# A change to a kernel

A Trainium2 kernel in raw Bass. Each change is traced through the code before it is run; then its result is given, and at the end why.

## The inputs

From the reference program:

~~~python
D_MODEL = 1024
BATCH = 1
SEQ = 512
DEPTH = 2
N_A_LAYERS = DEPTH // 2
N_B_LAYERS = DEPTH - N_A_LAYERS
PLE_DIM = 256
D_FF = 4 * D_MODEL
NORM_EPS = 1e-6
RWKV_HEAD = 64
RWKV_HEADS = D_MODEL // RWKV_HEAD
DECAY_LORA = max(32, int(round(D_MODEL ** 0.5 * 1.8 / 32)) * 32)
AAA_LORA = max(32, int(round(D_MODEL ** 0.5 * 1.8 / 32)) * 32)
GATE_LORA = max(32, int(round(0.6 * D_MODEL ** 0.8 / 32)) * 32)
GN_EPS = 64e-5
DIFF_HEAD = 64
DIFF_HEADS = D_MODEL // (2 * DIFF_HEAD)
DIFF_QK = DIFF_HEADS * 2 * DIFF_HEAD
DIFF_V = DIFF_HEADS * 2 * DIFF_HEAD
Q_BLOCK = 128
N_BUCKETS = 32
MAX_DIST = 128
kernel_name = "yoco_rwkv7_diffattn_hybrid"
_drawn_inputs = setup_inputs
def setup_inputs(seed: int = 0) -> dict:
    key = jax.random.key(seed)
    ks = iter(jax.random.split(key, 40))
    nrm = lambda shape, s: jax.random.normal(next(ks), shape, jnp.float32) * s
    uni = lambda shape, lo, hi: jax.random.uniform(next(ks), shape, jnp.float32, lo, hi)
    D, NA, NB = D_MODEL, N_A_LAYERS, N_B_LAYERS
    return {
        "x": nrm((BATCH, SEQ, D), 1.0),
        "p": nrm((DEPTH, BATCH, SEQ, PLE_DIM), 1.0),
        "norm_g": 1.0 + nrm((DEPTH, 3, D), 0.05),
        "mlp_w1": nrm((DEPTH, D, D_FF), D ** -0.5),
        "mlp_w2": nrm((DEPTH, D_FF, D), D_FF ** -0.5),
        "ple_w_up": nrm((DEPTH, PLE_DIM, D), PLE_DIM ** -0.5),
        "ple_w_gate": nrm((DEPTH, D, D), D ** -0.5),
        "rwkv_mix": uni((NA, 6, D), 0.0, 1.0),
        "rwkv_w_rkvo": nrm((NA, 4, D, D), D ** -0.5),
        "rwkv_w0": uni((NA, D), -4.0, 1.0),
        "rwkv_w1": nrm((NA, D, DECAY_LORA), D ** -0.5),
        "rwkv_w2": nrm((NA, DECAY_LORA, D), 0.5 * DECAY_LORA ** -0.5),
        "rwkv_a0": nrm((NA, D), 0.1),
        "rwkv_a1": nrm((NA, D, AAA_LORA), D ** -0.5),
        "rwkv_a2": nrm((NA, AAA_LORA, D), AAA_LORA ** -0.5),
        "rwkv_g1": nrm((NA, D, GATE_LORA), D ** -0.5),
        "rwkv_g2": nrm((NA, GATE_LORA, D), GATE_LORA ** -0.5),
        "rwkv_k_k": 0.85 + nrm((NA, D), 0.05),
        "rwkv_k_a": 1.0 + nrm((NA, D), 0.05),
        "rwkv_r_k": nrm((NA, RWKV_HEADS, RWKV_HEAD), 0.1),
        "rwkv_ln_w": 1.0 + nrm((NA, D), 0.05),
        "rwkv_ln_b": nrm((NA, D), 0.02),
        "kv_norm_g": 1.0 + nrm((D,), 0.05),
        "w_k_shared": nrm((D, DIFF_QK), D ** -0.5),
        "w_v_shared": nrm((D, DIFF_V), D ** -0.5),
        "k_norm_g": 1.0 + nrm((DIFF_HEAD,), 0.05),
        "diff_w_q": nrm((NB, D, DIFF_QK), D ** -0.5),
        "diff_q_norm_g": 1.0 + nrm((NB, DIFF_HEAD), 0.05),
        "diff_lam": nrm((NB, 4, DIFF_HEAD), 0.1),
        "diff_subln_g": 1.0 + nrm((NB, 2 * DIFF_HEAD), 0.05),
        "diff_w_o": nrm((NB, DIFF_V, D), DIFF_V ** -0.5),
        "rel_bias": nrm((N_BUCKETS, DIFF_HEADS), 0.5),
    }
def setup_inputs(seed=0):
    import zlib
    import numpy as np
    out = dict(_drawn_inputs(seed))
    spreads = {}
    factors = {'rwkv_w1': 2.931,
     'rwkv_w2': 2.918,
     'rwkv_a0': 2.71,
     'rwkv_k_k': 4.864,
     'rwkv_ln_b': 4.792,
     'kv_norm_g': 2.918,
     'k_norm_g': 5.953,
     'diff_q_norm_g': 5.622,
     'diff_lam': 7.351,
     'diff_subln_g': 3.316}
    for name, (base, spread) in spreads.items():
        noise = np.random.default_rng([zlib.crc32(name.encode()), seed]).standard_normal(out[name].shape)
        drawn = base * np.exp(spread * noise) if base else spread * noise
        out[name] = __import__('jax').numpy.asarray(drawn.astype(out[name].dtype))
    for name, factor in factors.items():
        out[name] = (out[name] * factor).astype(out[name].dtype)
    return out
~~~

## The kernel

This version passes the check below. Parts that the changes do not touch are left out, as marked.

~~~python
import math
from contextlib import ExitStack
import numpy as np
import concourse.bass as bass
from concourse import mybir
F32 = mybir.dt.float32
F32R = mybir.dt.float32r
ALU = mybir.AluOpType
ACT = mybir.ActivationFunctionType
AX = mybir.AxisListType
P = 128
D = 1024
S = 512
CT = D // P
TT = S // P
FF = 4 * D
PLE = 256
HD = 64
CH = 64
QUAD = 4
NQ = CT * S // (CH * QUAD)
BL = 32
HALF = NQ // 2
BUCKETS, MAX_DIST = 32, 128
LAMBDA_INIT = 0.8 - 0.6 * math.exp(-0.3)
KAPPA = math.exp(-0.5)
# ... lines 27 to 29 left out
 V_W0, V_A0, V_KK, V_KA, V_LNW, V_LNB, V_RK) = range(20)
NV = 20
MIX_R, MIX_W, MIX_K, MIX_V, MIX_A, MIX_G = range(6)
# ... lines 33 to 41 left out
C_END = C_SEG + S
# ... lines 43 to 79 left out
class Link:
# ... lines 81 to 86 left out
        self.eng.wait_ge(self.sem, self.n)
# ... lines 88 to 100 stand in the diff
          rwkv_w2, rwkv_a0, rwkv_a1, rwkv_a2, rwkv_g1, rwkv_g2, rwkv_k_k, rwkv_k_a, rwkv_r_k, rwkv_ln_w,
          rwkv_ln_b, kv_norm_g, w_k_shared, w_v_shared, k_norm_g, diff_w_q, diff_q_norm_g, diff_lam,
          diff_subln_g, diff_w_o, rel_bias, consts, out):
    bias_rows = nc.dram_tensor("bias_rows", [8, 640], F32, kind="Internal").ap()
    ctx = ExitStack()
    with ctx:
# ... lines 107 to 109 left out
        def at(name, offset, shape, dtype=F32):
            size = int(np.prod(shape[1:])) * 4
            assert offset + size <= slab_bytes, (name, offset, size)
            return nc.alloc_sbuf_tensor_at(name, shape, dtype, offset=base + offset)
        W_RAW, W_HI, W_LO, XH, XL, XX = 0, 16384, 32768, 49152, 65536, 81920
        ST, HIDH, HIDL, RSTD, TMP, CST = 98816, 180736, 186880, 193024, 195072, 203264
        wraw = at("wraw", W_RAW, [P, 2, 2048])
        whi = at("whi", W_HI, [P, 2, 2048], F32R)
        wlo = at("wlo", W_LO, [P, 2, 2048], F32R)
        xh = at("xh", XH, [P, CT, S], F32R)
        xl = at("xl", XL, [P, CT, S], F32R)
# ... lines 121 to 130 stand in the diff
        cst = at("cst", CST, [P, C_END])
        PV = at("PV", CST + 4 * C_END, [P, CT, NV])
        small = at("small", CST + 4 * C_END + 4 * CT * NV, [P, 224])
        x_ss, x_rms = small[:, 4:8], small[:, 112:116]
        hv = small[:, 0:4]
        omka = small[:, 12:20]
# ... lines 137 to 140 left out
        lamw = small[:, 108:112]
        subg = small[:, 160:161]
        qk_gain = small[:, 161:162]
        one_col = small[:, 184:217]
        St = at("St", ST, [P, 5, CT, S])
        LW, R_, K_, A_, V_ = range(5)
# ... lines 147 to 153 left out
        prep_a = at("prep_a", HIDH, [P, S])
        prep_b = at("prep_b", HIDL, [P, S])
# ... lines 156 to 181 left out
        KT = at("KT", ST, [P, CT, S])
# ... lines 183 to 196 left out
        pb = [ctx.enter_context(nc.psum_tensor(f"pb{i}", [P, S], F32)) for i in range(8)]
# ... lines 198 to 203 left out
        dg_a = cst[:, None, C_DGA:C_DGA + BL].to_broadcast([P, NB, BL])
# ... lines 205 to 211 stand in the diff
            x_unit kv_mm kv_ev bt_mm bt_ev lo_ev vz0 vz1 vb0 vb1 ks_mm ll_ev x5_mm xb_ev t5_mm tt_ev
# ... lines 213 to 224 left out
        def vec(c, v):
            return PV[:, c, v:v + 1]
        def block_rows(w, m2):
            return w.rearrange("(k p) n -> p k n", p=P)[:, :, bass.ds(m2 * 256, 256)]
# ... lines 229 to 251 left out
            return tmp[:, 2 + i % 2, :] if i < 14 else q_last[i - 14][:, :]
# ... lines 253 to 259 stand in the diff
                sp.dma_start(xtok[:, t, :], x[0, t * P:(t + 1) * P, :]).then_inc(s.x_in[t], 16)
            raw = (s.raw0, s.raw1)
            def slot_free(n):
                sp.wait_ge(s.w_lo, n - 1)
            def load(n, par, parts):
                for dst, src in parts:
                    sp.dma_start(dst, src).then_inc(raw[par], 16)
            r0 = wraw[:, 0, :]
            r1 = wraw[:, 1, :]
            def cols(r, w, k=CT):
                return r[:, 0:k * w].rearrange("p (k n) -> p k n", n=w)
            w1v = rwkv_w1[0].rearrange("(k p) n -> p k n", p=P)
# ... lines 272 to 281 stand in the diff
                        sp.wait_ge(s.w_lo, n0 + 2 * i + h - 1)
                        v = block_rows(w, 2 * i + h)
                        for q in range(2):
                            sp.dma_start(cols(wraw[:, (n0 + h) % 2, :], 256)[:, 4 * q:4 * q + 4, :],
                                         v[:, 4 * q:4 * q + 4, :]).then_inc(raw[(n0 + h) % 2], 16)
            def mlp(layer, n0):
                for half in range(2):
# ... lines 289 to 297 left out
                    with sp.Fori(0, 4) as i:
                        for h in range(2):
                            sp.wait_ge(s.w_lo, m0 + 2 * i + h - 1)
                            rows = mlp_w2[layer][half * 2048 + h * 1024:half * 2048 + (h + 1) * 1024, :]
                            v = block_rows(rows, i)
                            for q in range(2):
                                sp.dma_start(cols(wraw[:, (m0 + h) % 2, :], 256)[:, 4 * q:4 * q + 4, :],
                                             v[:, 4 * q:4 * q + 4, :]).then_inc(raw[(m0 + h) % 2], 16)
                    if half == 0:
                        sp.wait_ge(s.hid_rdy, 32 * layer + 16)
                        sp.dma_start(ptok[:, :, :], p[layer, 0].rearrange("(t p) d -> p t d", p=P)).then_inc(s.p_in, 16)
            def up(layer, n):
                slot_free(n)
# ... lines 311 to 317 stand in the diff
            sp.dma_start(gn_c[:, :], consts[:, C_CEN:C_HOT]).then_inc(s.gnc_in, 16)
            for k in range(2):
                sp.wait_ge(s.y_mm[k], HALF)
            for t in range(TT):
                sp.dma_start(xtok2[:, t, :], x[0, t * P:(t + 1) * P, :]).then_inc(s.x2_in, 16)
# ... lines 323 to 350 left out
        def _(pool):
# ... lines 352 to 360 left out
            def low(n, par, rng, first):
                pool.wait_ge(s.w_hi, n + 1)
                if not first:
                    pool.wait_ge(s.pe_step, 8 * (n - 1))
                if rng.stop == 2048:
                    front = slice(0, 1024)
                    pool.tensor_tensor(wlo[:, par, front], wraw[:, par, front], whi[:, par, front].bitcast(F32),
                                       ALU.subtract)
# ... lines 369 to 389 stand in the diff
            def even_blocks(q):
# ... lines 391 to 438 left out
        def _(pe):
            mm = pe.matmul
            def three(o, n, w, xs, first, last):
                (wh, wl), (ah, al) = w, xs
                mm(o, wh, ah, start=first, stop=False)
                mm(o, wh, al, start=False, stop=False)
                return mm(o, wl, ah, start=False, stop=last)
            def wslice(par, c0):
                return whi[:, par, c0:c0 + P], wlo[:, par, c0:c0 + P]
            def xs(k):
                return xh[:, k, :], xl[:, k, :]
            pe.wait_ge(s.cst_in, 16)
            def input_turn(c, t):
                return mm(pb[c][:, t * P:(t + 1) * P], xtok[:, t, c * P:(c + 1) * P], rstd[:, t * P:(t + 1) * P],
# ... lines 453 to 468 stand in the diff
            ins.then_inc(s.x_tr, 1)
# ... lines 470 to 478 left out
            def shared_total_two():
                for m in range(2):
# ... lines 481 to 487 stand in the diff
                        pe.wait_ge(s.x_ready, x_base + k + 1)
# ... lines 489 to 523 stand in the diff
                    j = c % 4
                    mm(pb[4 + c // 4][32 * j:32 * j + 32, :], bones[:, 0:P:4], tmp[:, c % 2, :], start=True, stop=True)\
                        .then_inc(s.kk_ps, 1)
                return f
            def kk_spread(c):
                def f():
                    pe.wait_ge(s.kk_rs, 1 + c // 4)
                    if c >= 3:
                        pe.wait_ge(s.kn, KB_BEFORE[c])
                    r = slice(32 * (c % 4), 32 * (c % 4) + 32)
                    mm(pb[KB_BANK[c]][:, :], ex2[r, :], rstd[r, :], start=True, stop=True).then_inc(s.kb_ps, 1)
                return f
            def b_score(q):
                def f():
                    c0, t = units_of(q)
# ... lines 539 to 559 left out
            def two_scores(q):
                def f():
                    b_score(q)()
                    b_score(q + 1)()
                return f
            def kk_two(c):
                def f():
# ... lines 567 to 588 stand in the diff
# ... lines 589 to 603 left out
            def k_score(q, u):
                c0, t = units_of(q)
# ... lines 606 to 1095 left out
        def _(act):
            A = act.activation
            raw = (s.raw0, s.raw1)
# ... lines 1099 to 1101 left out
            for dst, src in ((vrows[0:6, :], norm_g.rearrange("a b n -> (a b) n")), (vrows[6:7, :], row(kv_norm_g)),
                             (vrows[7:13, :], rwkv_mix[0]), (vrows[13:14, :], rwkv_w0), (vrows[14:15, :], rwkv_a0),
# ... lines 1104 to 1111 stand in the diff
                if free is not None:
                    act.wait_ge(s.pe_step, free + k + 1)
                if gain is None:
                    A(xh[:, k, :], src, ACT.Copy).then_inc(s.x_hi, 1)
                else:
                    A(xh[:, k, :], src, ACT.Copy, scale=gain).then_inc(s.x_hi, 1)
# ... lines 1118 to 1122 left out
            for t in range(TT):
                act.wait_ge(s.x_in[t], 16)
                if t >= 2:
                    act.wait_ge(s.x_sq, t - 1)
                A(tmp[:, 2 * (t % 2):2 * (t % 2) + 2, :].rearrange("p a b -> p (a b)"), xtok[:, t, :], ACT.Square,
                  accum_out=x_ss[:, t:t + 1]).then_inc(s.x_sq, 1)
# ... lines 1129 to 1194 stand in the diff
                    act.wait_ge(s.kb_ps, 4)
                A(rstd[:, :], pb[4 + i][:, :], ACT.Sqrt, bias=eps_0).then_inc(s.kk_rt, 1)
            def decays(c):
                act.wait_ge(s.g_cum, 16)
                act.wait_ge(s.dec, 8)
                if 2 <= c < 6:
                    act.wait_ge(s.prep, c - 1)
                A(inverse_decay(c), St[:, R_, c, :], ACT.Exp, scale=KAPPA).then_inc(s.exps, 1)
                A(gC[:, c * 8:(c + 1) * 8], St[:, R_, c, CH - 1:S:CH], ACT.Exp, scale=-KAPPA).then_inc(s.exps, 1)
                act.wait_ge(s.exps, 3 * c + 2)
                A(St[:, R_, c, :], St[:, R_, c, :], ACT.Exp, scale=-KAPPA).then_inc(s.exps, 1)
            def raw_scores(q):
# ... lines 1207 to 1258 stand in the diff
                return t[:, :, :].rearrange("p u t -> p (u t)")
# ... lines 1260 to 1313 left out
            def square(c):
                if c == 0:
                    for x in range(2):
                        act.wait_ge(s.y_ev[x], NQ)
                    A(small[0:1, 180:181], small[0:1, 84:85], ACT.Sqrt)
                if c >= 4:
                    act.wait_ge(s.gn_ps, 1)
                A(y_square[c % 4], St[:, LW, c, :], ACT.Square).then_inc(s.gn_sq, 1)
# ... lines 1322 to 1361 left out
            def square(c, slot, src_sem, src_count):
                i = squares[0]
                squares[0] += 1
                act.wait_ge(src_sem, src_count)
                if i >= 2 and i not in (PE_SUMS, PE_SUMS + 1):
                    act.wait_ge(s.acc, added(i) if slot == 2 else added(i - 1))
                A(tmp[:, slot, :], X[:, c, 0:S], ACT.Square).then_inc(s.sq_rdy, 1)
# ... lines 1369 to 1544 left out
        def _(dve):
            link = Link(dve, s.vec_link)
            tt, stt, ts = dve.tensor_tensor, dve.scalar_tensor_tensor, dve.tensor_scalar
            dve.memset(eps_n, NORM_EPS).then_inc(s.vec_link, 1)
            dve.memset(eps_g, GN_EPS).then_inc(s.vec_link, 1)
            link.n = 2
# ... lines 1551 to 1582 stand in the diff
                for k in range(ahead):
                    mixed(k)
# ... lines 1585 to 1592 stand in the diff
                if z.stop:
# ... lines 1594 to 1601 stand in the diff
                for m, mix in ((0, MIX_W), (1, MIX_A)):
# ... lines 1603 to 1659 stand in the diff
                dve.reciprocal(rstd[:, :], rstd[:, :]).then_inc(s.kk_rs, 1)
            def prep(c):
                lw, k, a = (St[:, kind, c, :] for kind in (LW, K_, A_))
# ... lines 1663 to 1681 left out
            def r_tiles(b):
                dve.wait_ge(s.pe_step, 8 * (N_R + b + 1))
                for m in range(2):
                    c = 2 * b + m
                    dve.wait_ge(s.exps, 3 * c + 3)
# ... lines 1687 to 1693 stand in the diff
# ... lines 1694 to 1698 left out
# ... lines 1699 to 1705 stand in the diff
                prep(c)
            dve.wait_ge(s.prep, 8)
            dve.wait_ge(s.vec_link, link.n)
# ... lines 1709 to 2081 left out
~~~

## The check

Each version is built for the chip and then run in the instruction-level simulator with its race detector on. The run must end, and the outputs must be finite and agree with the reference within bounds. A version can fail by a data race, a semaphore race, a deadlock, NaN or inf, wrong values, a read of memory that it has not written, or a refusal by the build. The simulator fills memory that was never written with NaN and refuses most reads of bytes that still belong to an earlier tile.

## Change 1, to the kernel above

~~~diff
--- before.py
+++ after.py
@@ -88,13 +88,13 @@
     def __call__(self, ins):
         self.mark(ins)
         self.wait()
-N_W1, N_A1, N_G1, N_WA2, N_K, N_R, N_V, N_G2, N_WO = 0, 1, 2, 3, 4, 8, 12, 16, 17
+N_OLD, N_NEW, N_K0, N_K1, N_G1, N_WA2, N_K2, N_K3, N_R, N_V, N_G2, N_WO = 0, 1, 2, 3, 4, 5, 6, 7, 8, 12, 16, 17
 L_MLP = (21, 74)
 N_KS, N_VS, N_Q, N_DO = 58, 62, 66, 70
 N_ALL = 111
-X_W, X_A, X_G, X_K, X_R, X_V, X_Y, X_M0, X_P0, X_KV, X_Q, X_O, X_M1, X_P1 = (8 * i for i in range(14))
+X_H, X_K, X_G, X_R, X_V, X_Y, X_M0, X_P0, X_KV, X_Q, X_O, X_M1, X_P1 = (8 * i for i in range(13))
 PE_SUMS = 22
-DX_POOL = 5
+H_ACT, H_DVE = (0, 1, 3, 5, 7), (2, 4, 6)
 def added(i):
     return i if i <= PE_SUMS else max(PE_SUMS, i - 2)
 def trunk(nc, x, p, norm_g, mlp_w1, mlp_w2, ple_w_up, ple_w_gate, rwkv_mix, rwkv_w_rkvo, rwkv_w0, rwkv_w1,
@@ -121,10 +121,13 @@
         X = at("X", XX, [P, CT, S + 4])
         lora_h = at("lora_h", HIDH, [P, 3, S], F32R)
         lora_l = at("lora_l", HIDL, [P, 3, S], F32R)
-        rate_h = at("rate_h", ST + 2 * 16384 + 4 * 2048, [P, S], F32R)
-        rate_l = at("rate_l", ST + 2 * 16384 + 5 * 2048, [P, S], F32R)
-        wa_raw = at("wa_raw", ST + 16384 + 6 * 2048, [P, 1024])
-        wa_h = at("wa_h", ST + 2 * 16384 + 2 * 2048, [P, 1024], F32R)
+        lora_f = at("lora_f", HIDL, [P, 3, S])
+        hh = at("hh", ST, [P, CT, S + 4], F32R)
+        hl = at("hl", ST + 16512, [P, CT, S + 4], F32R)
+        rate_h = at("rate_h", ST + 3 * 16384 + 6 * 2048, [P, S], F32R)
+        rate_l = at("rate_l", ST + 3 * 16384 + 7 * 2048, [P, S], F32R)
+        wa_raw = at("wa_raw", ST + 3 * 16384 + 4 * 2048, [P, 1024])
+        wa_h = at("wa_h", ST + 2 * 16384 + 4 * 2048, [P, 1024], F32R)
         wa_l = at("wa_l", ST + 2 * 16384 + 6 * 2048, [P, 1024], F32R)
         rstd = at("rstd", RSTD, [P, S])
         tmp = at("tmp", TMP, [P, 4, S])
@@ -205,7 +208,7 @@
         dg_b = cst[:, None, C_DGB:C_DGB + BL].to_broadcast([P, NB, BL])
         tri_r = cst[:, None, C_TRS + CH:C_TRS + 2 * CH].to_broadcast([P, QUAD, CH])
         names = """gnc_in raw0 raw1 w_hi w_lo pe_step cst_in cst2_in x_in0 x_in1 x_in2 x_in3 rows_in hrows_in x2_in p_in lam_in hot_in
-            rel_in bvec_out strip_in out_st x_tr x_sq x_rt x_rs x_dg dx par_tr par_ev small_set gains lam_s lam_e
+            rel_in bvec_out strip_in out_st x_tr x_sq x_rt x_rs x_dg dx par_tr par_ev small_set edge_set w_sub gains lam_s lam_e
             h_ready h_act wa_in x_edge mix_b x_hi x_ready dx_v acc norm_ps norm_rt dense_a dense_v act_link vec_link pool_link
             w_mix lora_hi lora_rdy g_cum dec exps kk_sq kk_ps kk_rt kk_rs kb_ps kn prep
             bs_mm nl_raw nl_mask inv_ld inv_lk inv_d tdg
@@ -253,7 +256,9 @@
         def inverse_decay(c):
             return (prep_a, prep_b)[c % 2][:, :] if c < 6 else St[:, V_, c, :]
         def mix_place(i, k):
-            return k % 4 if i != 4 else 2 + k % 2
+            return 2 + k % 2 if i == 3 else k % 4
+        def h_made(k):
+            return (s.h_act, H_ACT.index(k) + 1) if k in H_ACT else (s.h_ready, H_DVE.index(k) + 1)
         @block.sync
         def _(sp):
             for t in range(TT):
@@ -272,10 +277,23 @@
             a1v = rwkv_a1[0].rearrange("(k p) n -> p k n", p=P)
             g1v = rwkv_g1[0].rearrange("(k p) n -> p k n", p=P)
             load(0, 0, [(cols(r0, P)[:, :, 0:64], w1v), (cols(r0, P)[:, :, 64:128], a1v)])
-            load(2, 1, [(cols(r1, 256)[:, :, 0:128], g1v[:, :, 0:128]),
-                        (cols(r1, 256)[:, :, 128:256], g1v[:, :, 32:160])])
+            def quarter(w, m2, par):
+                for q in range(2):
+                    sp.dma_start(cols(wraw[:, par, :], 256)[:, 4 * q:4 * q + 4, :],
+                                 block_rows(w, m2)[:, 4 * q:4 * q + 4, :]).then_inc(raw[par], 16)
+            key_w = rwkv_w_rkvo[0, 1]
+            quarter(key_w, 0, 1)
             sp.dma_start(wa_raw[0:64, :], rwkv_w2[0]).then_inc(s.wa_in, 16)
             sp.dma_start(wa_raw[64:128, :], rwkv_a2[0]).then_inc(s.wa_in, 16)
+            sp.wait_ge(s.w_lo, N_NEW + 1)
+            quarter(key_w, 1, 0)
+            sp.wait_ge(s.w_lo, N_K0 + 1)
+            load(N_G1, 1, [(cols(r1, 256)[:, :, 0:128], g1v[:, :, 0:128]),
+                           (cols(r1, 256)[:, :, 128:256], g1v[:, :, 32:160])])
+            sp.wait_ge(s.w_lo, N_K1 + 1)
+            quarter(key_w, 2, 0)
+            sp.wait_ge(s.w_lo, N_G1 + 1)
+            quarter(key_w, 3, 1)
             def square(w, n0):
                 with sp.Fori(0, 2) as i:
                     for h in range(2):
@@ -311,7 +329,6 @@
                 v = ple_w_up[layer].rearrange("(k p) n -> p k n", p=P)
                 dst = cols(wraw[:, n % 2, :], 1024, 2)
                 load(n, n % 2, [(dst[:, k:k + 1, :], v[:, k:k + 1, :]) for k in range(2)])
-            square(rwkv_w_rkvo[0, 1], N_K)
             square(rwkv_w_rkvo[0, 0], N_R)
             square(rwkv_w_rkvo[0, 2], N_V)
             sp.wait_ge(s.bt_mm, HALF // 2)
@@ -369,21 +386,23 @@
                     rng = slice(1024, 2048)
                 pool.tensor_tensor(wlo[:, par, rng], wraw[:, par, rng], whi[:, par, rng].bitcast(F32),
                                    ALU.subtract).then_inc(s.w_lo, 1)
-            low(0, 0, slice(0, 1024), True)
-            for k in range(DX_POOL):
-                pool.wait_ge(s.h_act if k % 2 else s.h_ready, k // 2 + 1)
-                if k == 0:
-                    pool.wait_ge(s.x_edge, 1)
+            pool.wait_ge(s.w_mix, 2)
+            pool.tensor_tensor(wraw[:, 0, 0:1024], wraw[:, 0, 0:1024], wraw[:, 0, 1024:2048], ALU.subtract).then_inc(s.w_sub, 1)
+            pool.wait_ge(s.x_edge, 1)
+            for k in range(CT):
+                pool.wait_ge(*h_made(k))
                 pool.tensor_tensor(St[:, V_, k, :], X[:, k, 3:3 + S], X[:, k, 4:4 + S], ALU.subtract).then_inc(s.dx, 1)
             def lows(n0, n1):
                 assert (n1 - n0) % 2 == 0
                 with pool.Fori(0, (n1 - n0) // 2) as i:
                     for h in range(2):
                         low(n0 + 2 * i + h, (n0 + h) % 2, slice(0, 2048), False)
-            pool.wait_ge(s.w_lo, N_K + 1)
-            pool.wait_ge(s.pe_step, 24)
-            low(N_K + 1, 1, slice(0, 2048), True)
-            lows(N_K + 2, N_V + 4)
+            pool.wait_ge(s.w_lo, N_WA2 + 1)
+            pool.wait_ge(s.pe_step, 8 * (N_K1 + 1))
+            low(N_K2, 0, slice(0, 2048), True)
+            pool.wait_ge(s.pe_step, 8 * (N_G1 + 1))
+            low(N_K3, 1, slice(0, 2048), True)
+            lows(N_R, N_V + 4)
             link = Link(pool, s.pool_link)
             pool.wait_ge(s.pe_step, 8 * N_G2)
             pool.tensor_copy(Xc[:, :, BL:CH], cst[:, None, C_QUAR:C_QUAR + BL].to_broadcast([P, QUAD, BL])).then_inc(s.x_unit, 1)
@@ -453,16 +472,16 @@
                           start=True, stop=True)
             for t in range(TT):
                 pe.wait_ge(s.x_dg, t + 1)
-                if t == 2:
+                for c in range(CT - 1):
+                    ins = input_turn(c, t)
+                    if t == TT - 1:
+                        ins.then_inc(s.x_tr, 1)
+                if t == TT - 2:
                     pe.wait_ge(s.rows_in, 160)
                     for k in range(CT):
                         pe.transpose(pb[7][:, k * NV:(k + 1) * NV], vrows[:, k * P:(k + 1) * P], ident[0:NV, 0:NV])
                     pe.wait_ge(s.hrows_in, 80)
                     pe.transpose(pb[7][:, CT * NV:CT * NV + 3], hrows[:, :], ident[0:3, 0:3]).then_inc(s.par_tr, 1)
-                for c in range(CT - 1):
-                    ins = input_turn(c, t)
-                    if t == TT - 1:
-                        ins.then_inc(s.x_tr, 1)
             pe.wait_ge(s.par_ev, 2)
             for t in range(TT):
                 ins = input_turn(CT - 1, t)
@@ -481,7 +500,7 @@
                     pe.wait_ge(s.sq_rdy, PE_SUMS + m + 1)
                     ins = mm(pb[4][:, :], ones, tmp[:, m, :], start=False, stop=m == 1)
                 ins.then_inc(s.norm_ps, 1)
-            def dense_block(n, par, pair, width=2, x_base=None, hook=None, rows=None):
+            def dense_block(n, par, pair, width=2, x_base=None, hook=None, src=xs):
                 pe.wait_ge(s.w_lo, n + 1)
                 for k in range(CT):
                     if x_base is not None:
@@ -489,35 +508,27 @@
                     if hook and k in hook:
                         hook[k]()
                     for m in range(width):
-                        ins = three(pb[2 * pair + m][:, :], n, wslice(par, k * P * width + m * P), xs(k),
+                        ins = three(pb[2 * pair + m][:, :], n, wslice(par, k * P * width + m * P), src(k),
                                     k == 0, k == CT - 1)
                     ins.then_inc(s.pe_step, 1)
-            pe.wait_ge(s.h_ready, 2)
-            pe.wait_ge(s.x_ready, 3)
-            for n, x_base in ((N_W1, X_W), (N_A1, X_A)):
+            def h_and_prev(c0):
+                return lambda k: (hh[:, k, c0:c0 + S], hl[:, k, c0:c0 + S])
+            pe.wait_ge(*h_made(0))
+            for n, c0 in ((N_OLD, 3), (N_NEW, 4)):
                 pe.wait_ge(s.w_lo, n + 1)
                 for k in range(CT):
-                    pe.wait_ge(s.x_ready, x_base + k + 1)
-                    three(pb[2][:, :], n, wslice(0, 1024 * n + k * P), xs(k), n == N_W1 and k == 0, n == N_A1 and k == CT - 1)\
-                        .then_inc(s.pe_step, 1)
-            pe.wait_ge(s.h_act, 1)
-            dense_block(2, 1, 0, 2, X_G)
-            pe.wait_ge(s.w_lo, 4)
-            pe.wait_ge(s.lora_rdy, 4)
-            for g in range(8):
-                if g == 0:
-                    pe.wait_ge(s.dense_a, 2)
-                elif g == 1:
-                    pe.wait_ge(s.dense_a, 4)
-                else:
-                    pe.wait_ge(s.dense_a, 4 + 2 * (g - 1))
-                pair = 1 - g % 2
-                low_rank = (lora_h[:, 0, :], lora_l[:, 0, :]) if g < 4 else (rate_h[:, :], rate_l[:, :])
-                for m in range(2):
-                    c = (2 * g + m) % 8
-                    w = (wa_h[:, c * P:(c + 1) * P], wa_l[:, c * P:(c + 1) * P])
-                    ins = three(pb[2 * pair + m][:, :], 3, w, low_rank, True, True)
-                ins.then_inc(s.pe_step, 1)
+                    pe.wait_ge(s.x_ready, X_H + k + 1)
+                    three(pb[0][:, :], n, wslice(0, 1024 * (1 - n) + k * P), h_and_prev(c0)(k), n == N_OLD and k == 0,
+                          n == N_NEW and k == CT - 1).then_inc(s.pe_step, 1)
+            for k in (4, 5):
+                pe.wait_ge(*h_made(k))
+            dense_block(N_K0, 1, 2, 2, X_K)
+            for k in (2, 3):
+                pe.wait_ge(*h_made(k))
+            dense_block(N_K1, 0, 1)
+            pe.wait_ge(s.dense_a, 2)
+            pe.wait_ge(*h_made(1))
+            dense_block(N_G1, 1, 0, 2, X_G, None, h_and_prev(4))
             def kk_total(c):
                 def f():
                     pe.wait_ge(s.kk_sq, c + 1)
@@ -567,22 +578,35 @@
                     kk_spread(c)()
                     kk_spread(c + 1)()
                 return f
-            hooks = {1: {3: kk_total(0), 4: kk_total(1)}, 2: {3: kk_total(2), 4: kk_total(3)},
-                     3: {3: kk_total(4), 4: kk_total(5)}, 4: {4: kk_total(6), 5: kk_total(7), 6: kk_spread(0), 7: kk_two(1)},
-                     5: {5: kk_spread(3)}, 8: {7: kk_spread(4)},
-                     9: {1: two_scores(0), 2: kk_spread(5), 3: two_scores(2), 4: kk_spread(6), 5: two_scores(4),
-                         6: kk_spread(7), 7: two_scores(6)}, 11: {5: two_scores(8)}}
-            for t in range(12):
+            pe.wait_ge(s.w_lo, N_WA2 + 1)
+            pe.wait_ge(s.lora_rdy, 4)
+            for g in range(8):
+                pe.wait_ge(s.dense_a, 6 + 2 * g)
+                if g in (4, 5):
+                    kk_total(g - 4)()
+                pair = 1 - g % 2
+                low_rank = (lora_h[:, 0, :], lora_l[:, 0, :]) if g < 4 else (rate_h[:, :], rate_l[:, :])
+                for m in range(2):
+                    c = (2 * g + m) % 8
+                    w = (wa_h[:, c * P:(c + 1) * P], wa_l[:, c * P:(c + 1) * P])
+                    ins = three(pb[2 * pair + m][:, :], N_WA2, w, low_rank, True, True)
+                ins.then_inc(s.pe_step, 1)
+            pe.wait_ge(s.dense_a, 22)
+            dense_block(N_K2, 0, 1, 2, None, {5: kk_total(2), 6: kk_total(3)})
+            pe.wait_ge(s.dense_a, 24)
+            dense_block(N_K3, 1, 0)
+            hooks = {0: {2: kk_total(4), 3: kk_total(5), 6: kk_total(6), 7: kk_total(7)},
+                     1: {1: kk_spread(0), 2: kk_two(1), 6: kk_spread(3)}, 4: {7: kk_spread(4)},
+                     5: {1: two_scores(0), 2: kk_spread(5), 3: two_scores(2), 5: two_scores(4), 6: kk_spread(6), 7: two_scores(6)},
+                     6: {2: kk_spread(7)}, 7: {5: two_scores(8)}}
+            for t in range(8):
                 if t < 2:
-                    pe.wait_ge(s.dense_a, 18 + 2 * t)
+                    pe.wait_ge(s.dense_a, 26 + 2 * t)
                 elif t < 6:
-                    pe.wait_ge(s.dense_a, 20 + 2 * (t - 1))
-                elif t < 10:
-                    pe.wait_ge(s.dense_v, 2 * (t - 5))
+                    pe.wait_ge(s.dense_v, 2 * (t - 1))
                 else:
-                    pe.wait_ge(s.dense_a, 28 + 2 * (t - 9))
-                dense_block(N_K + t, t % 2, 1 - t % 2, 2, {0: X_K, 4: X_R, 8: X_V}.get(t),
-                            hooks.get(t))
+                    pe.wait_ge(s.dense_a, 28 + 2 * (t - 5))
+                dense_block(N_R + t, t % 2, 1 - t % 2, 2, {0: X_R, 4: X_V}.get(t), hooks.get(t))
             pe.wait_ge(s.prep, CT)
             pe.wait_ge(s.dense_v, 8)
             def unit(h):
@@ -1104,8 +1128,8 @@
                              (vrows[15:16, :], rwkv_k_k), (vrows[16:17, :], rwkv_k_a), (vrows[17:18, :], rwkv_ln_w),
                              (vrows[18:19, :], rwkv_ln_b), (vrows[19:20, :], rwkv_r_k.rearrange("o h n -> o (h n)"))):
                 act.dma_start(dst, src).then_inc(s.rows_in, 16)
-            def high(n, par, steps=None):
-                act.wait_ge(raw[par], 16 * (n - par))
+            def high(n, par, steps=None, loads=None):
+                act.wait_ge(raw[par], 16 * (n - par) if loads is None else loads)
                 act.wait_ge(s.pe_step, 8 * (n - 1) if steps is None else steps)
                 A(whi[:, par, :], wraw[:, par, :], ACT.Copy).then_inc(s.w_hi, 1)
             def split_high(k, src, gain, free):
@@ -1129,66 +1153,90 @@
                 act.wait_ge(s.x_sq, t + 1)
                 A(x_rms[:, t:t + 1], x_ss[:, t:t + 1], ACT.Sqrt, bias=eps_n, scale=1.0 / D).then_inc(s.x_rt, 1)
             act.wait_ge(s.par_ev, 1)
-            for c in range(CT):
+            def h_high(c):
                 act.wait_ge(s.x_tr, c + 1)
-                A(xh[:, c, :], pb[c][:, :], ACT.Copy, scale=vec(c, V_N00)).then_inc(s.x_hi, 1)
-                if c % 2:
-                    A(X[:, c, 4:4 + S], pb[c][:, :], ACT.Copy, scale=vec(c, V_N00)).then_inc(s.h_act, 1)
-                if c == 1:
-                    act.wait_ge(s.raw0, 32)
-                    A(whi[:, 0, 0:1024], wraw[:, 0, 0:1024], ACT.Copy).then_inc(s.w_hi, 1)
+                A(hh[:, c, 4:4 + S], pb[c][:, :], ACT.Copy, scale=vec(c, V_N00)).then_inc(s.x_hi, 1)
+            def h_copy(c):
+                act.wait_ge(s.x_ready, X_H + c + 1)
+                A(X[:, c, 4:4 + S], pb[c][:, :], ACT.Copy, scale=vec(c, V_N00)).then_inc(s.h_act, 1)
+            h_high(0)
+            h_high(1)
             act.wait_ge(s.w_mix, 2)
             A(whi[:, 0, 1024:2048], wraw[:, 0, 1024:2048], ACT.Copy).then_inc(s.w_hi, 1)
-            for k in range(CT):
-                act.wait_ge(s.dx, k + 1 if k < DX_POOL else DX_POOL)
-                if k >= DX_POOL:
-                    act.wait_ge(s.dx_v, k - DX_POOL + 1)
-                split_high(k, St[:, V_, k, :], None, 0)
-                if k == 3:
-                    act.wait_ge(s.raw1, 32)
-                    A(whi[:, 1, :], wraw[:, 1, :], ACT.Copy).then_inc(s.w_hi, 1)
-            act.wait_ge(s.wa_in, 32)
-            A(wa_h[:, :], wa_raw[:, :], ACT.Copy).then_inc(s.w_hi, 1)
-            def mix_high(i, k, free):
-                act.wait_ge(s.mix_b, 8 * (i - 2) + k + 1)
-                split_high(k, tmp[:, mix_place(i, k), :], None, free)
+            h_copy(0)
+            for c in range(2, CT):
+                h_high(c)
+            act.wait_ge(s.w_sub, 1)
+            A(whi[:, 0, 0:1024], wraw[:, 0, 0:1024], ACT.Copy).then_inc(s.w_hi, 1)
+            h_copy(1)
+            h_copy(3)
+            high(N_K0, 1, 0, 32)
+            h_copy(5)
+            h_copy(7)
+            def mix_high(i, k, free, dst=xh[:, :, :]):
+                act.wait_ge(s.mix_b, 8 * (i - 1) + k + 1)
+                if free is not None:
+                    act.wait_ge(s.pe_step, free + k + 1)
+                A(dst[:, k, :], tmp[:, mix_place(i, k), :], ACT.Copy).then_inc(s.x_hi, 1)
             def mixes(i, free):
                 for k in range(CT):
                     mix_high(i, k, free)
-            mixes(2, 8 * 1)
+            def key_taken(b, n):
+                act.wait_ge(s.pe_step, 8 * (n + 1))
+                for m in range(2):
+                    A(St[:, K_, 2 * b + m, :], pb[(4, 2, 2, 0)[b] + m][:, :], ACT.Copy).then_inc(s.dense_a, 1)
+            def kk_square(c):
+                if c >= 2:
+                    act.wait_ge(s.kk_ps, c - 1)
+                else:
+                    act.wait_ge(s.x_ready, X_G + CT)
+                act.wait_ge(s.dense_a, (2, 2, 2, 2, 20, 20, 20, 20)[c] + c + 1)
+                A(tmp[:, c % 2, :], St[:, K_, c, :], ACT.Square, scale=vec(c, V_KK)).then_inc(s.kk_sq, 1)
+            for k in range(CT):
+                mix_high(1, k, None)
+                if k == 4:
+                    high(N_K1, 0, 16, 64)
             act.wait_ge(s.pe_step, 16)
-            A(rstd[0:64, :], pb[2][0:64, :], ACT.Tanh).then_inc(s.dense_a, 1)
-            A(rstd[64:128, :], pb[2][64:128, :], ACT.Copy).then_inc(s.dense_a, 1)
-            act.wait_ge(s.dense_a, 2)
-            for dst, r, z in ((lora_h[:, 0, :], slice(0, 64), slice(64, 128)), (rate_h[:, :], slice(64, 128), slice(0, 64))):
-                A(dst[r], rstd[r, :], ACT.Copy).then_inc(s.lora_hi, 1)
-                A(dst[z], rstd[z, :], ACT.Copy, scale=0.0).then_inc(s.lora_hi, 1)
-            act.wait_ge(s.pe_step, 24)
+            A(rstd[0:64, :], pb[0][0:64, :], ACT.Tanh).then_inc(s.dense_a, 1)
+            A(rstd[64:128, :], pb[0][64:128, :], ACT.Copy).then_inc(s.dense_a, 1)
+            for k in range(CT):
+                if k == 2:
+                    high(N_G1, 1, 24, 64)
+                if k == 5:
+                    act.wait_ge(s.dense_a, 2)
+                    for dst, r, z in ((lora_h[:, 0, :], slice(0, 64), slice(64, 128)), (rate_h[:, :], slice(64, 128), slice(0, 64))):
+                        A(dst[r], rstd[r, :], ACT.Copy).then_inc(s.lora_hi, 1)
+                        A(dst[z], rstd[z, :], ACT.Copy, scale=0.0).then_inc(s.lora_hi, 1)
+                mix_high(2, k, None, hh[:, :, 4:4 + S])
+            key_taken(0, N_K0)
+            kk_square(0)
+            kk_square(1)
+            act.wait_ge(s.wa_in, 32)
+            A(wa_h[:, :], wa_raw[:, :], ACT.Copy).then_inc(s.w_hi, 1)
+            key_taken(1, N_K1)
+            high(N_K2, 0, 32)
+            A(small[0:1, 180:181], small[0:1, 84:85], ACT.Sigmoid)
+            act.wait_ge(s.pe_step, 8 * (N_G1 + 1))
             for m in range(2):
-                A(St[:, K_, m, :], pb[m][:, :], ACT.Sigmoid).then_inc(s.dense_a, 1)
-            act.wait_ge(s.dense_a, 3)
-            A(lora_h[:, 1, :], St[:, K_, 0, :], ACT.Copy).then_inc(s.lora_hi, 1)
-            act.wait_ge(s.dense_a, 4)
-            A(lora_h[0:96, 2, :], St[0:96, K_, 1, :], ACT.Copy, scale=0.0).then_inc(s.lora_hi, 1)
-            A(lora_h[96:128, 2, :], St[96:128, K_, 1, :], ACT.Copy).then_inc(s.lora_hi, 1)
-            high(4, 0, 16)
+                A(lora_f[:, 1 + m, :], pb[m][:, :], ACT.Sigmoid).then_inc(s.dense_a, 1)
             for g in range(8):
-                act.wait_ge(s.pe_step, 24 + g + 1)
+                act.wait_ge(s.pe_step, 8 * N_WA2 + g + 1)
                 for m in range(2):
                     c = (2 * g + m) % 8
                     kind, bias = (LW, V_W0) if g < 4 else (A_, V_A0)
                     A(St[:, kind, c, :], pb[2 * (1 - g % 2) + m][:, :], ACT.Sigmoid, bias=vec(c, bias))\
                         .then_inc(s.dense_a, 1)
-                mix_high(3, g, 8 * 2)
-            high(5, 1, 24)
+            high(N_K3, 1, 40)
+            act.wait_ge(s.dense_a, 8)
+            act.wait_ge(s.lam_s, 1)
+            A(lora_h[:, 1, :], lora_f[:, 1, :], ACT.Copy).then_inc(s.lora_hi, 1)
+            A(lora_h[0:96, 2, :], lora_f[0:96, 2, :], ACT.Copy, scale=0.0).then_inc(s.lora_hi, 1)
+            A(lora_h[96:128, 2, :], lora_f[96:128, 2, :], ACT.Copy).then_inc(s.lora_hi, 1)
+            kk_square(2)
+            kk_square(3)
             def decay_before(c):
                 act.wait_ge(s.g_cum, 2 * c + 2)
-                A(St[:, LW, c, :], (prep_a, prep_b)[c % 2][:, :], ACT.Exp, scale=-KAPPA).then_inc(s.dec, 1)
-            def kk_square(c):
-                if c >= 2:
-                    act.wait_ge(s.kk_ps, c - 1)
-                act.wait_ge(s.dense_a, 20 + c + 1)
-                A(tmp[:, c % 2, :], St[:, K_, c, :], ACT.Square, scale=vec(c, V_KK)).then_inc(s.kk_sq, 1)
+                A(St[:, LW, c, :], St[:, LW, c, :], ACT.Exp, scale=-KAPPA).then_inc(s.dec, 1)
             def kk_root(i):
                 act.wait_ge(s.kk_ps, 4 * i + 4)
                 if i:
@@ -1207,52 +1255,53 @@
                 act.wait_ge(s.bs_mm, q + 1)
                 A(NL[q // HALF][:, QUAD * (q % HALF):QUAD * (q % HALF + 1), :].rearrange("p u t -> p (u t)"),
                   pb[score_bank(q)][:, :], ACT.Copy).then_inc(s.nl_raw, 1)
-            for t in range(12):
-                n = N_K + t
-                if t == 9:
+            A(lamw[:, 2:4], lamw[:, 0:2], ACT.Exp).then_inc(s.lam_e, 1)
+            for c in range(CT):
+                decay_before(c)
+            key_taken(2, N_K2)
+            for k in range(CT):
+                mix_high(3, k, 8 * N_K3)
+                if k == 1:
+                    high(N_R, 0)
+                elif k == 4:
+                    kk_square(4)
+                    kk_square(5)
+                elif k == 5:
+                    key_taken(3, N_K3)
+                elif k == 6:
+                    high(N_R + 1, 1)
+            kk_square(6)
+            kk_square(7)
+            kk_root(0)
+            decays(0)
+            decays(1)
+            for t in range(8):
+                n = N_R + t
+                if t == 5:
                     act.wait_ge(s.prep, QUAD)
                     act.wait_ge(s.dense_v, QUAD)
                     act.wait_ge(s.x_ready, X_V + CT)
-                if t == 9:
                     for m in range(HALF):
                         raw_scores(m)
                 if t == 3:
-                    kk_root(0)
-                    mixes(4, 8 * (N_K + 3))
-                if t == 7:
-                    mixes(5, 8 * (N_R + 3))
-                if t < 4 or t >= 8:
-                    kind, c = (K_, 2 * t) if t < 4 else (V_, 2 * (t - 8))
-                    if t == 11:
+                    mixes(4, 8 * (N_R + 3))
+                if t >= 4:
+                    c = 2 * (t - 4)
+                    if t == 7:
                         act.wait_ge(s.prep, CT)
                     act.wait_ge(s.pe_step, 8 * (n + 1))
                     for m in range(2):
-                        A(St[:, kind, c + m, :], pb[2 * (1 - t % 2) + m][:, :], ACT.Copy).then_inc(s.dense_a, 1)
-                if t < 4:
-                    kk_square(2 * t)
-                    kk_square(2 * t + 1)
+                        A(St[:, V_, c + m, :], pb[2 * (1 - t % 2) + m][:, :], ACT.Copy).then_inc(s.dense_a, 1)
                 if n + 2 < N_G2:
                     high(n + 2, t % 2)
-                if t < 4:
-                    if t == 0:
-                        act.wait_ge(s.lam_s, 1)
-                        A(lamw[:, 2:4], lamw[:, 0:2], ACT.Exp).then_inc(s.lam_e, 1)
-                        for c in range(5):
-                            decay_before(c)
-                    if t == 1:
-                        for c in range(5, CT):
-                            decay_before(c)
-                    if t == 3:
-                        decays(0)
-                        decays(1)
-                elif t == 4:
+                if t == 0:
                     decays(2)
                     decays(3)
-                elif t == 5:
+                elif t == 1:
                     kk_root(1)
                     decays(4)
                     decays(5)
-                elif t == 7:
+                elif t == 3:
                     decays(6)
                     decays(7)
             def flat(t):
@@ -1551,32 +1600,33 @@
             dve.wait_ge(s.vec_link, 2)
             dve.memset(eps_0, 0.0).then_inc(s.small_set, 1)
             dve.memset(X[:, :, 0:4], 0.0).then_inc(s.x_edge, 1)
+            for t in (hh, hl):
+                dve.memset(t[:, :, 0:4], 0.0).then_inc(s.edge_set, 1)
             link(dve.memset(one_col, 0.0))
             link(dve.memset(one_col[:, 1:2], 1.0))
             dve.wait_ge(s.cst_in, 16)
             for t in range(TT):
-                if t == 3:
-                    dve.wait_ge(s.par_tr, 1)
-                    dve.tensor_copy(PV[:, :, :], pb[7][:, 0:CT * NV].rearrange("p (c v) -> p c v", v=NV)).then_inc(s.par_ev, 1)
-                    dve.tensor_copy(hv[:, 0:3], pb[7][:, CT * NV:CT * NV + 3]).then_inc(s.par_ev, 1)
                 dve.wait_ge(s.x_rt, t + 1)
                 dve.reciprocal(x_rms[:, t:t + 1], x_rms[:, t:t + 1]).then_inc(s.x_rs, 1)
                 dve.wait_ge(s.x_rs, t + 1)
                 ts(rstd[:, t * P:(t + 1) * P], ident, x_rms[:, t:t + 1], None, ALU.mult).then_inc(s.x_dg, 1)
+            dve.wait_ge(s.par_tr, 1)
+            dve.tensor_copy(PV[:, :, :], pb[7][:, 0:CT * NV].rearrange("p (c v) -> p c v", v=NV)).then_inc(s.par_ev, 1)
+            dve.tensor_copy(hv[:, 0:3], pb[7][:, CT * NV:CT * NV + 3]).then_inc(s.par_ev, 1)
             dve.wait_ge(s.par_ev, 2)
-            link(ts(omka, PV[:, :, V_KA], -1.0, 1.0, ALU.mult, ALU.add))
-            link(ts(qk_gain, hv[:, 1:2], HD ** -0.5, hv[:, 0:1], ALU.mult, ALU.mult))
-            link(ts(subg, hv[:, 2:3], 1.0 - LAMBDA_INIT, None, ALU.mult))
             def norm_finish(i):
                 dve.wait_ge(s.norm_rt, i)
                 link(dve.reciprocal(rstd[:, :], rstd[:, :]))
             def low(k, src, n):
                 dve.wait_ge(s.x_hi, n + 1)
                 tt(xl[:, k, :], src, xh[:, k, :].bitcast(F32), ALU.subtract).then_inc(s.x_ready, 1)
-            def mixes(i, mix):
-                ahead = 2 if i != 4 else 1
+            def mixes(i, mix, dst=(xh[:, :, :], xl[:, :, :]), weights=None):
+                ahead = 1 if i == 3 else 2
+                high, rest = dst
                 def mixed(k):
-                    if k >= 2 * ahead or i > 2:
+                    if i == 1:
+                        dve.wait_ge(s.dx, k + 1)
+                    if k >= 2 * ahead or i > 1:
                         dve.wait_ge(s.x_ready, 8 * i + max(k - 2 * ahead, -1) + 1)
                     stt(tmp[:, mix_place(i, k), :], St[:, V_, k, :], vec(k, V_MIX + mix), X[:, k, 4:4 + S], ALU.mult, ALU.add)\
                         .then_inc(s.mix_b, 1)
@@ -1585,8 +1635,11 @@
                 for k in range(CT):
                     if k + ahead < CT:
                         mixed(k + ahead)
-                    dve.wait_ge(s.mix_b, 8 * (i - 2) + k + 1)
-                    low(k, tmp[:, mix_place(i, k), :], 8 * i + k)
+                    dve.wait_ge(s.mix_b, 8 * (i - 1) + k + 1)
+                    dve.wait_ge(s.x_hi, 8 * i + k + 1)
+                    tt(rest[:, k, :], tmp[:, mix_place(i, k), :], high[:, k, :].bitcast(F32), ALU.subtract).then_inc(s.x_ready, 1)
+                    if k == 3 and weights:
+                        weights()
             def lora_low(dst, high, src, r):
                 z = slice(64, 128) if r == slice(0, 64) else slice(0, r.start)
                 tt(dst[r], src[r], high[r].bitcast(F32), ALU.subtract).then_inc(s.lora_rdy, 1)
@@ -1594,8 +1647,8 @@
                     ts(dst[z], src[z], 0.0, None, ALU.mult).then_inc(s.lora_rdy, 1)
             def weight_low(n, dst, src, high):
                 dve.wait_ge(s.w_hi, n + 1)
-                if n == 1:
-                    dve.wait_ge(s.w_lo, 1)
+                if n in (N_K1, N_G1):
+                    dve.wait_ge(s.pe_step, 16 if n == N_K1 else 24)
                 tt(dst, src, high.bitcast(F32), ALU.subtract).then_inc(s.w_lo, 1)
             def weight_mixes():
                 dve.wait_ge(s.raw0, 32)
@@ -1603,57 +1656,41 @@
                     w, mixed = (wraw[:, 0, 1024 * j:1024 * j + 1024].rearrange("p (k c) -> p k c", c=P)[:, :, 64 * m:64 * m + 64]
                                 for j in range(2))
                     tt(mixed, w, PV[:, :, V_MIX + mix:V_MIX + mix + 1].to_broadcast([P, CT, 64]), ALU.mult).then_inc(s.w_mix, 1)
+            weight_mixes()
+            dve.wait_ge(s.edge_set, 2)
             for k in range(CT):
-                if k % 2:
-                    dve.wait_ge(s.h_act, k // 2 + 1)
-                else:
-                    dve.wait_ge(s.x_hi, k + 1)
+                dve.wait_ge(s.x_hi, k + 1)
+                stt(hl[:, k, 4:4 + S], pb[k][:, :], vec(k, V_N00), hh[:, k, 4:4 + S].bitcast(F32), ALU.mult, ALU.subtract)\
+                    .then_inc(s.x_ready, 1)
+                if k in H_DVE:
                     ts(X[:, k, 4:4 + S], pb[k][:, :], vec(k, V_N00), None, ALU.mult).then_inc(s.h_ready, 1)
-                stt(xl[:, k, :], pb[k][:, :], vec(k, V_N00), xh[:, k, :].bitcast(F32), ALU.mult, ALU.subtract).then_inc(s.x_ready, 1)
-                if k == 3:
-                    weight_mixes()
-            for k in range(DX_POOL, CT):
-                if k % 2:
-                    dve.wait_ge(s.h_act, k // 2 + 1)
-                else:
-                    dve.wait_ge(s.h_ready, k // 2 + 1)
-                tt(St[:, V_, k, :], X[:, k, 3:3 + S], X[:, k, 4:4 + S], ALU.subtract).then_inc(s.dx_v, 1)
-            weight_low(1, wlo[:, 0, 1024:2048], wraw[:, 0, 1024:2048], whi[:, 0, 1024:2048])
-            for k in range(CT):
-                if k < DX_POOL:
-                    dve.wait_ge(s.dx, k + 1)
-                else:
-                    dve.wait_ge(s.dx_v, k - DX_POOL + 1)
-                low(k, St[:, V_, k, :], CT + k)
-                if k == 4:
-                    weight_low(2, wlo[:, 1, :], wraw[:, 1, :], whi[:, 1, :])
-            weight_low(3, wa_l[:, :], wa_raw[:, :], wa_h[:, :])
+                if k == 1:
+                    weight_low(N_OLD, wlo[:, 0, 1024:2048], wraw[:, 0, 1024:2048], whi[:, 0, 1024:2048])
+                if k == CT - 1:
+                    weight_low(N_NEW, wlo[:, 0, 0:1024], wraw[:, 0, 0:1024], whi[:, 0, 0:1024])
+            weight_low(N_K0, wlo[:, 1, :], wraw[:, 1, :], whi[:, 1, :])
+            mixes(1, MIX_K)
+            weight_low(N_K1, wlo[:, 0, :], wraw[:, 0, :], whi[:, 0, :])
+            link(ts(omka, PV[:, :, V_KA], -1.0, 1.0, ALU.mult, ALU.add))
+            link(ts(qk_gain, hv[:, 1:2], HD ** -0.5, hv[:, 0:1], ALU.mult, ALU.mult))
+            link(ts(subg, hv[:, 2:3], 1.0 - LAMBDA_INIT, None, ALU.mult))
+            mixes(2, MIX_G, (hh[:, :, 4:4 + S], hl[:, :, 4:4 + S]),
+                  lambda: weight_low(N_G1, wlo[:, 1, :], wraw[:, 1, :], whi[:, 1, :]))
+            dve.wait_ge(s.lora_hi, 4)
+            lora_low(lora_l[:, 0, :], lora_h[:, 0, :], rstd[:, :], slice(0, 64))
+            lora_low(rate_l[:, :], rate_h[:, :], rstd[:, :], slice(64, 128))
+            weight_low(N_WA2, wa_l[:, :], wa_raw[:, :], wa_h[:, :])
             dve.wait_ge(s.lam_in, 16)
             link(tt(lrow[:, 0:2, :], lrow[:, 0:4:2, :], lrow[:, 1:4:2, :], ALU.mult))
             dve.tensor_reduce(lamw[:, 0:2], lrow[:, 0:2, :], AX.X, ALU.add).then_inc(s.lam_s, 1)
-            mixes(2, MIX_G)
-            dve.wait_ge(s.lora_hi, 4)
-            lora_low(lora_l[:, 0, :], lora_h[:, 0, :], rstd[:, :], slice(0, 64))
-            lora_low(rate_l[:, :], rate_h[:, :], rstd[:, :], slice(64, 128))
-            dve.wait_ge(s.lora_hi, 5)
-            lora_low(lora_l[:, 1, :], lora_h[:, 1, :], St[:, K_, 0, :], slice(0, 128))
-            dve.wait_ge(s.lora_hi, 7)
-            lora_low(lora_l[:, 2, :], lora_h[:, 2, :], St[:, K_, 1, :], slice(96, 128))
-            dve.wait_ge(s.pe_step, 16)
-            weight_low(4, wlo[:, 0, :], wraw[:, 0, :], whi[:, 0, :])
-            mixes(3, MIX_K)
             def log_decays(c):
                 if c == 0:
                     dve.wait_ge(s.cst2_in, 16)
-                    dve.wait_ge(s.lora_rdy, 7)
-                    dve.wait_ge(s.pe_step, 8 * N_K)
-                dve.wait_ge(s.dense_a, 4 + c + 1)
+                dve.wait_ge(s.dense_a, 8 + c + 1)
                 dve.tensor_tensor_scan(St[:, R_, c, :], cst[:, C_SEG:C_SEG + S], St[:, LW, c, :], 0.0, ALU.mult, ALU.add)\
                     .then_inc(s.g_cum, 1)
                 dve.wait_ge(s.g_cum, 2 * c + 1)
-                if c >= 2:
-                    dve.wait_ge(s.dec, c - 1)
-                tt((prep_a, prep_b)[c % 2][:, :], St[:, R_, c, :], St[:, LW, c, :], ALU.subtract).then_inc(s.g_cum, 1)
+                tt(St[:, LW, c, :], St[:, R_, c, :], St[:, LW, c, :], ALU.subtract).then_inc(s.g_cum, 1)
             def kk_invert(i):
                 dve.wait_ge(s.kk_rt, i + 1)
                 link(ts(rstd[:, :], rstd[:, :], 1e-12, None, ALU.max))
@@ -1687,7 +1724,11 @@
                     tt(St[:, R_, c, :], St[:, R_, c, :], pb[2 * (1 - b % 2) + m][:, :], ALU.mult).then_inc(s.dense_v, 1)
             for c in range(CT):
                 log_decays(c)
-            mixes(4, MIX_R)
+            dve.wait_ge(s.lora_hi, 5)
+            lora_low(lora_l[:, 1, :], lora_h[:, 1, :], lora_f[:, 1, :], slice(0, 128))
+            dve.wait_ge(s.lora_hi, 7)
+            lora_low(lora_l[:, 2, :], lora_h[:, 2, :], lora_f[:, 2, :], slice(96, 128))
+            mixes(3, MIX_R)
             dve.wait_ge(s.lam_e, 1)
             link(tt(lamf, lamw[:, 2:3], lamw[:, 3:4], ALU.subtract))
             link(ts(lamf, lamf, LAMBDA_INIT, None, ALU.add))
@@ -1699,7 +1740,7 @@
             r_tiles(1)
             prep(3)
             r_tiles(2)
-            mixes(5, MIX_V)
+            mixes(4, MIX_V)
             kk_invert(1)
             r_tiles(3)
             for c in range(QUAD, CT):
~~~

### Trace

1. The hunks, in order.
- Constants: weights are renumbered OLD 0, NEW 1, K0 2, K1 3, G1 4, WA2 5, K2 6, K3 7. X_H=0, X_K=8, X_G=16, X_R=24, X_V=32. H_ACT and H_DVE split the h copies.
- Buffers: new `lora_f`, `hh`, `hl`; `rate_h`, `rate_l`, `wa_raw`, `wa_h` move.
- Semaphores: `edge_set` and `w_sub` are added.
- `mix_place`, `h_made`: tmp slots, and counts on h_act/h_ready.
- SP: key quarters and G1 are loaded in a new order on raw0/raw1.
- Pool: the weight subtraction, all eight dx, `low` for K2 and K3, then lows from N_R.
- PE: parameter transposes move after input turns; OLD/NEW go to bank 0, K0 to banks 4,5, K1 to 2,3, G1 to 0,1; then WA2, K2, K3; the hook table has eight blocks.
- ACT: h_high/h_copy, mix_high with `dst`, key_taken, kk_square, gate order, in-place decay_before.
- DVE: edge memsets, PV copy moved, hl lows, mixes with `dst`, log_decays without prep buffers.

2. Weight counters. w_hi goes OLD 1, NEW 2, K0 3, K1 4, G1 5, WA2 6, K2 7, K3 8, matching ACT's order. Loads: raw0 is 32 after w1/a1, 64 after quarter 1 and 96 after quarter 2; ACT waits 32 through w_mix, 64 for K1, and 16*6=96 for K2. raw1 is 32, 64, 96; ACT waits 32, 64, 16*(7-1)=96. These agree. SP reloads slot 0 after w_lo 2 and slot 1 after w_lo 3, each after the lows that read wraw.

3. Can whi or wlo be rewritten under PE? K1's high waits pe_step 16 and its low waits 16, with OLD/NEW ending at 16. G1 waits 24 on both. K2's high waits 32, and Pool waits `8 * (N_K1 + 1)` = 32. K3 waits 40 on both. No overlap.

4. Parameter transposes. PE issues them after the t=2 turns and signals par_tr. DVE finishes all four x_dg first, which need only x_rt from ACT, then waits par_tr. ACT waits par_ev 1 only after its four x_rt. PE's t=3 needs x_dg 4, already independent of par_tr. No cycle. Bank 7 turns follow `pe.wait_ge(s.par_ev, 2)`.

5. Do banks still hold h when reused? OLD writes pb[0] after h_made(0) = h_act 1, from h_copy(0), which itself waited x_ready 1 from DVE's read. K0 waits h_made(4)=h_ready 2 and h_made(5)=h_act 4. K1 waits for 2 and 3. G1 waits dense_a 2 (the Tanh and Copy out of pb[0]) and h_made(1). All are closed by those waits.

6. Byte ranges relative to ST. One kind takes 8*512*4 = 16384 bytes: LW 0, R_ 16384, K_ 32768, A_ 49152, V_ 65536. `hh` is [P, 8, 516] at 0: 8*2064 = 16512 bytes, ending at 16512. `hl` starts at 16512 and ends at 33024, so it reaches 256 bytes beyond 32768, into K_ chunk 0. hl chunk 7 begins at 16512+7*2064 = 30960; the shared bytes are its columns 452 to 515, and in K_ they are columns 0 to 63 of chunk 0.

7. Who writes and reads these bytes, and is the sharing ordered? DVE first writes hl[7] for h. NEW reads it to column 515, finishing by pe_step 16. `mixes(2, MIX_G, (hh..., hl...))` then writes `rest[:, 7, :]`, which is hl[:, 7, 4:516], after `dve.wait_ge(s.x_hi, 24)`. G1 reads it through h_and_prev(4) at k=7, after x_ready 24, and ends at pe_step 40.
ACT writes K_ chunk 0 in `key_taken(0, N_K0)`, right after mix_high(2, 7). Its only wait is `act.wait_ge(s.pe_step, 8 * (n + 1))` = 24, the end of K0. PE passes that before K1 and G1.

8. Could another ACT wait supply the order? Walk ACT before key_taken(0): pe_step 16 for Tanh; high(N_G1) waits raw1 64 and pe_step 24; dense_a 2; mix_high(2,7) waits mix_b 16, which 8*(2-1)+7+1 gives. mix_b 16 marks DVE's mixed value in tmp, issued before the hl[7] subtraction. None implies x_ready 24 or pe_step 40. The wait `act.wait_ge(s.x_ready, X_G + CT)` stands in kk_square(0), after key_taken(0), and guards tmp only.
On the other side, DVE's hl[7] write waits for x_hi 24, raised by mix_high(2,7), not for dense_a 3 from the key copy. PE waits dense_a 2 before G1; dense_a 6 comes only after it.
Thus ACT's write of K_[0, 0:64] is unordered with DVE's write of hl[7, 452:516], and also with PE's G1 read at k=7. The engines run independently and synchronize only through semaphores (the Trainium skill's architecture overview), so nothing closes this. Depending on the order, the key's first 64 tokens or the gate's low part can be damaged.

9. Other overlays. wa_raw occupies A_ chunks 4,5; rate_h and rate_l occupy A_ 6,7; wa_h is K_ 4,5 and wa_l K_ 6,7. key_taken(1) writes K_ 2,3 only. Gates g=6 and g=7 overwrite wa_raw and the rates after their PE groups; K2's result overwrites wa_h after all groups. LW gates over hh follow G1's pe_step 40. R_ scans over hl start from dense_a 9, also after G1. lora_f and lora_l share addresses with equal layouts, and the subtraction is in place element by element, after ACT's copies by lora_hi.

10. Accumulators. dense_a: 2 Tanh/Copy, 6 keys, 8 G1 sigmoids, 24 gates, 26 K2, 28 K3. PE's 6+2g, 22, 24, 26 and 28 wait for the matching bank's evacuation. kk_square's 3 to 6 and 25 to 28 match. No deadlock appears. The place of xtok is left out, so whether the early hh write touches it cannot be judged.

11. Forecast: the counters and bank handovers hold, but the 256 bytes where hl enters K_ are shared by ACT's key copy, DVE's hl write and PE's G1 read with no ordering. It is present on every schedule as a missing order, so the race detector should report it before any numerical comparison.

Verdict before the run: it fails with a data race (chance of passing: 6 in 100).

### Result

The version was refused by the build.

~~~text
AssertionError: memset: ap has dtype dt.float32r, which MEMSET cannot write (the compiler back end fails NEFF generation with NCC_IXCG864, an ISA check); memset a float32 bitcast of the access pattern instead, ap.bitcast(dt.float32), which fills it with the constant's float32 bits (a float32r matmul truncates the low 12 mantissa bits of whatever the tile holds)
  line 2120, in kernel: build(nc, [(n, arrays[f"in_{n}_dram"].shape) for n in _INS + ["consts"]])
  line 2112, in build: trunk(nc, *args, out)
  line 1593, in trunk: @block.vector
  line 1604, in _: dve.memset(t[:, :, 0:4], 0.0).then_inc(s.edge_set, 1)
~~~

## Trying a fix

The build refuses `dve.memset(t[:, :, 0:4], 0.0)`: MEMSET cannot write float32r. Change 1 declares `hh` and `hl` as F32R and adds this loop over both; the other memsets in its hunks write F32 tiles. The repair can give the instruction a float32 view of the same bytes, as the message proposes; zero keeps its bits, and the matmul operands stay F32R. The build stopped before the race of steps 6 to 8 could show. `key_taken(0, N_K0)` writes K_ chunk 0 after `pe_step` 24, while `hl` chunk 7 is written by DVE and read by G1 until `pe_step` 40. A wait for 40 orders both, since G1 waited for `x_ready` 24; waiting only for `x_ready` would leave PE's read open.

~~~diff
--- before.py
+++ after.py
@@ -1209,4 +1209,5 @@
                         A(dst[z], rstd[z, :], ACT.Copy, scale=0.0).then_inc(s.lora_hi, 1)
                 mix_high(2, k, None, hh[:, :, 4:4 + S])
+            act.wait_ge(s.pe_step, 8 * (N_G1 + 1))
             key_taken(0, N_K0)
             kk_square(0)
@@ -1602,5 +1603,5 @@
             dve.memset(X[:, :, 0:4], 0.0).then_inc(s.x_edge, 1)
             for t in (hh, hl):
-                dve.memset(t[:, :, 0:4], 0.0).then_inc(s.edge_set, 1)
+                dve.memset(t[:, :, 0:4].bitcast(F32), 0.0).then_inc(s.edge_set, 1)
             link(dve.memset(one_col, 0.0))
             link(dve.memset(one_col[:, 1:2], 1.0))
~~~

The bitcast removes the refused dtype, and the wait orders the key copy after G1. It adds no cycle: K1 and G1 use banks 2, 3 and 0, 1, G1 needs only `dense_a` 2, and its weights and mixes are issued before the wait. Counts are unchanged. The remaining risk is the left-out placement of `xtok` and other early tiles against `hh`, `hl` and `wa_raw`, or a build rule on the shifted float32r operands. Chance of passing: 70 in 100.

The patched version passed the check.

The run confirms the bitcast and the patched program, though not on a chip; the race rests on the printed waits and stays unproven by a run. The bitcast cures the refusal. The wait gives up overlap of both key copies with K1 and G1; chunk 1 needs only 24. "G1 needs only `dense_a` 2" omits `h_made(1)`, which ACT raises before the new wait; the low halves of its weights and mixes come from DVE, which needs nothing that ACT does after that wait. `eps_0` is declared in left-out lines, so its F32 is assumed.

## Why change 1 failed

The rule comes from the message: MEMSET takes no float32r access pattern. A slice such as `t[:, :, 0:4]` keeps its tile's dtype, so the assertion fires on the loop's first trip, with `hh`, while `trunk` emits the vector block. Before the change neither tile existed, and `X`, which `at` makes F32 by default, was the tile with cleared edges. OLD reads from column 3, so the zero there still matters.

On a chip. The build refuses this version, so no program exists and nothing reaches a chip.

The trace in hindsight. Step 1 listed "edge memsets" under DVE, but no later step asked whether the added instruction was legal. The dtype `F32R` in the declarations, beside an uncast `t[:, :, 0:4]`, showed the operand. The dtype limit of MEMSET itself is taken from the message; the printed code gives a hint, since its other memsets with visible declarations go to F32.

Steps 6 to 8 describe a separate overlap whose arithmetic recounts correctly. By the printed waits it is an unordered access, but no run reported it: the failing version was never simulated, and the patched version already carries the wait that orders it.

The hook table of step 1 has entries for six of the eight blocks, not for all eight.

Step 11 was wrong to expect the race detector to report first, and the verdict was wrong to name a data race. A refusal while the instructions are emitted precedes any simulation, so the overlap could not be the first failure.

To carry over. When a change adds a memset, or changes the dtype of a tile that a memset writes, check the dtype of the access pattern that the memset writes. MEMSET cannot write float32r; a float32 bitcast of the same bytes can be written instead.
